# Expert-phase start: split refill of the first gate/up slot, and a later token list transpose and count on PE and DVE

A Trainium2 kernel in raw Bass, reviewed for correctness before it was run.

## The reference

~~~python
import jax, jax.numpy as jnp
from jax import lax
import numpy as np
D_MODEL = 1024
BATCH = 1
SEQ = 512
DEPTH = 1
D_MIX = D_MODEL
EPS = 1e-6
GLA_HEADS = 4
GLA_DK = D_MODEL // 32
GLA_DV = D_MODEL // 16
GLA_QK = GLA_HEADS * GLA_DK
GLA_W = GLA_HEADS * GLA_DV
GLA_RANK = 16
GLA_TAU = 16.0
GLA_CHUNK = 64
FNET_GROUPS = 4
FNET_DG = D_MODEL // 16
FNET_W = FNET_GROUPS * FNET_DG
MLA_HEADS = 8
MLA_NOPE = D_MODEL // 16
MLA_ROPE = D_MODEL // 32
MLA_V = D_MODEL // 16
MLA_Q_RANK = D_MODEL // 4
MLA_KV_RANK = D_MODEL // 8
MLA_W = MLA_HEADS * MLA_V
ROPE_THETA = 10000.0
Q_BLOCK = 128
IN_SPLITS = (GLA_QK, GLA_QK, GLA_W, GLA_W, GLA_RANK, GLA_RANK, FNET_W, MLA_Q_RANK, MLA_KV_RANK, MLA_ROPE)
IN_WIDTH = GLA_QK * 2 + GLA_W * 2 + GLA_RANK * 2 + FNET_W + MLA_Q_RANK + MLA_KV_RANK + MLA_ROPE
N_GROUPS = 4
EXPERTS_PER_GROUP = 8
N_EXPERTS = N_GROUPS * EXPERTS_PER_GROUP
TOP_K = 2
D_EXPERT = D_MODEL // 4
kernel_name = "hybrid_gla_fnet_mla_hmoe_encoder"
def rms_norm(x, g):
    xf = x.astype(jnp.float32)
    y = xf * lax.rsqrt(jnp.mean(xf * xf, axis=-1, keepdims=True) + EPS)
    return (y * g.astype(jnp.float32)).astype(x.dtype)
def rope_tables(positions):
    inv = 1.0 / (ROPE_THETA ** (jnp.arange(0, MLA_ROPE, 2, dtype=jnp.float32) / MLA_ROPE))
    ang = positions.astype(jnp.float32)[..., None] * inv
    return jnp.cos(ang), jnp.sin(ang)
def apply_rope(x, cos, sin):
    x1, x2 = jnp.split(x.astype(jnp.float32), 2, axis=-1)
    return jnp.concatenate([x1 * cos - x2 * sin, x1 * sin + x2 * cos], axis=-1).astype(x.dtype)
def gla_direction(q, k, v, log_a, inclusive):
    B, S, H, dk = q.shape
    dv = v.shape[-1]
    C = GLA_CHUNK
    N = S // C
    f32 = jnp.float32
    qc = q.astype(f32).reshape(B, N, C, H, dk)
    kc = k.astype(f32).reshape(B, N, C, H, dk)
    vc = v.astype(f32).reshape(B, N, C, H, dv)
    b = jnp.cumsum(log_a.reshape(B, N, C, H, dk), axis=2)
    b_last = b[:, :, -1]
    q_dec = qc * jnp.exp(b)
    k_inv = kc * jnp.exp(-b)
    k_end = kc * jnp.exp(b_last[:, :, None] - b)
    mask = jnp.tril(jnp.ones((C, C), dtype=bool), 0 if inclusive else -1)
    att = jnp.where(mask, jnp.einsum('bnihd,bnjhd->bnhij', q_dec, k_inv), 0.0)
    o_intra = jnp.einsum('bnhij,bnjhv->bnihv', att, vc)
    kv = jnp.einsum('bnjhd,bnjhv->nbhdv', k_end, vc)
    decay = jnp.exp(b_last).transpose(1, 0, 2, 3)
    def step(state, inp):
        kv_n, dec_n = inp
        return dec_n[..., None] * state + kv_n, state
    _, s_prev = lax.scan(step, jnp.zeros((B, H, dk, dv), f32), (kv, decay))
    o_inter = jnp.einsum('bnihd,nbhdv->bnihv', q_dec, s_prev)
    return (o_intra + o_inter).reshape(B, S, H, dv)
def gla_mixer(q, k, v, g, a_f, a_b, wa_f, ba_f, wa_b, ba_b, norm_g):
    B, S, _ = q.shape
    qh = q.reshape(B, S, GLA_HEADS, GLA_DK) * (GLA_DK ** -0.5)
    kh = k.reshape(B, S, GLA_HEADS, GLA_DK)
    vh = v.reshape(B, S, GLA_HEADS, GLA_DV)
    log_af = (jax.nn.log_sigmoid((a_f @ wa_f + ba_f).astype(jnp.float32)) / GLA_TAU).reshape(B, S, GLA_HEADS, GLA_DK)
    log_ab = (jax.nn.log_sigmoid((a_b @ wa_b + ba_b).astype(jnp.float32)) / GLA_TAU).reshape(B, S, GLA_HEADS, GLA_DK)
    o_f = gla_direction(qh, kh, vh, log_af, True)
    o_b = jnp.flip(gla_direction(jnp.flip(qh, 1), jnp.flip(kh, 1), jnp.flip(vh, 1), jnp.flip(log_ab, 1), False), 1)
    o = rms_norm(o_f + o_b, norm_g).reshape(B, S, GLA_W)
    return (o * jax.nn.silu(g.astype(jnp.float32))).astype(q.dtype)
def fnet_mixer(u, w_mix):
    B, S, _ = u.shape
    uf = u.astype(jnp.float32).reshape(B, S, FNET_GROUPS, FNET_DG)
    f = jnp.fft.fft2(uf, axes=(1, 3), norm='ortho').real
    y = jnp.einsum('bsgc,gcd->bsgd', f, w_mix.astype(jnp.float32))
    return y.reshape(B, S, FNET_W).astype(u.dtype)
def mla_mixer(c_q, c_kv, k_r, cos, sin, q_norm_g, w_uq, kv_norm_g, w_ukv):
    B, S, _ = c_q.shape
    q = (rms_norm(c_q, q_norm_g) @ w_uq).reshape(B, S, MLA_HEADS, MLA_NOPE + MLA_ROPE)
    q_nope = q[..., :MLA_NOPE]
    q_rope = apply_rope(q[..., MLA_NOPE:], cos[:, :, None], sin[:, :, None])
    kv = (rms_norm(c_kv, kv_norm_g) @ w_ukv).reshape(B, S, MLA_HEADS, MLA_NOPE + MLA_V)
    k_nope = kv[..., :MLA_NOPE]
    v = kv[..., MLA_NOPE:]
    k_rope = apply_rope(k_r, cos, sin)
    scale = (MLA_NOPE + MLA_ROPE) ** -0.5
    nb = S // Q_BLOCK
    qn_blocks = q_nope.reshape(B, nb, Q_BLOCK, MLA_HEADS, MLA_NOPE).transpose(1, 0, 2, 3, 4)
    qr_blocks = q_rope.reshape(B, nb, Q_BLOCK, MLA_HEADS, MLA_ROPE).transpose(1, 0, 2, 3, 4)
    def attend(blk):
        qn, qr = blk
        s = (jnp.einsum('bqhd,bkhd->bhqk', qn, k_nope, preferred_element_type=jnp.float32)
             + jnp.einsum('bqhr,bkr->bhqk', qr, k_rope, preferred_element_type=jnp.float32)) * scale
        p = jax.nn.softmax(s, axis=-1)
        return jnp.einsum('bhqk,bkhv->bqhv', p.astype(v.dtype), v)
    o = lax.map(attend, (qn_blocks, qr_blocks))
    return o.transpose(1, 0, 2, 3, 4).reshape(B, S, MLA_W)
def hier_moe(h, w_rg, b_rg, w_re, b_re, w_gate, w_up, w_down):
    B, S, D = h.shape
    t = h.reshape(B * S, D)
    f32 = jnp.float32
    grp_p = jax.nn.softmax((t @ w_rg + b_rg).astype(f32), axis=-1)
    grp_w, grp_idx = lax.top_k(grp_p, 1)
    exp_logits = (t @ w_re + b_re).astype(f32).reshape(-1, N_GROUPS, EXPERTS_PER_GROUP)
    in_grp = jnp.einsum('tg,tge->te', jax.nn.one_hot(grp_idx[:, 0], N_GROUPS, dtype=f32), exp_logits)
    e_w, e_idx = lax.top_k(jax.nn.softmax(in_grp, axis=-1), TOP_K)
    e_w = e_w / jnp.sum(e_w, axis=-1, keepdims=True)
    expert_id = grp_idx * EXPERTS_PER_GROUP + e_idx
    combine = jnp.sum(jax.nn.one_hot(expert_id, N_EXPERTS, dtype=f32) * (grp_w * e_w)[..., None], axis=1)
    y = jnp.zeros(t.shape, f32)
    for e in range(N_EXPERTS):
        he = jax.nn.silu(t @ w_gate[e]) * (t @ w_up[e])
        y = y + combine[:, e:e + 1] * (he @ w_down[e]).astype(f32)
    return y.reshape(B, S, D).astype(h.dtype)
def setup_inputs(seed: int = 0) -> dict:
    key = jax.random.key(seed)
    ks = jax.random.split(key, 32)
    nrm = lambda k, shape, s: jax.random.normal(k, shape, jnp.float32) * s
    gain = lambda k, shape: 1.0 + 0.02 * jax.random.normal(k, shape, jnp.float32)
    L = DEPTH
    x = jax.random.normal(ks[0], (BATCH, SEQ, D_MODEL), jnp.float32)
    positions = (jnp.arange(SEQ, dtype=jnp.int32)[None, :]
                 + jax.random.randint(ks[1], (BATCH, 1), 0, 1024, dtype=jnp.int32))
    return {
        "x": x,
        "positions": positions,
        "norm1_g": gain(ks[2], (L, D_MODEL)),
        "w_in": nrm(ks[3], (L, D_MODEL, IN_WIDTH), D_MODEL ** -0.5),
        "gla_wa_f": nrm(ks[4], (L, GLA_RANK, GLA_QK), GLA_RANK ** -0.5),
        "gla_ba_f": nrm(ks[5], (L, GLA_QK), 0.1),
        "gla_wa_b": nrm(ks[6], (L, GLA_RANK, GLA_QK), GLA_RANK ** -0.5),
        "gla_ba_b": nrm(ks[7], (L, GLA_QK), 0.1),
        "gla_norm_g": gain(ks[8], (L, GLA_DV)),
        "fnet_w": nrm(ks[9], (L, FNET_GROUPS, FNET_DG, FNET_DG), FNET_DG ** -0.5),
        "mla_q_norm_g": gain(ks[10], (L, MLA_Q_RANK)),
        "mla_w_uq": nrm(ks[11], (L, MLA_Q_RANK, MLA_HEADS * (MLA_NOPE + MLA_ROPE)), MLA_Q_RANK ** -0.5),
        "mla_kv_norm_g": gain(ks[12], (L, MLA_KV_RANK)),
        "mla_w_ukv": nrm(ks[13], (L, MLA_KV_RANK, MLA_HEADS * (MLA_NOPE + MLA_V)), MLA_KV_RANK ** -0.5),
        "w_out": nrm(ks[14], (L, D_MIX, D_MODEL), D_MIX ** -0.5),
        "norm2_g": gain(ks[15], (L, D_MODEL)),
        "moe_w_rg": nrm(ks[16], (L, D_MODEL, N_GROUPS), D_MODEL ** -0.5),
        "moe_b_rg": nrm(ks[17], (L, N_GROUPS), 0.01),
        "moe_w_re": nrm(ks[18], (L, D_MODEL, N_EXPERTS), D_MODEL ** -0.5),
        "moe_b_re": nrm(ks[19], (L, N_EXPERTS), 0.01),
        "moe_w_gate": nrm(ks[20], (L, N_EXPERTS, D_MODEL, D_EXPERT), D_MODEL ** -0.5),
        "moe_w_up": nrm(ks[21], (L, N_EXPERTS, D_MODEL, D_EXPERT), D_MODEL ** -0.5),
        "moe_w_down": nrm(ks[22], (L, N_EXPERTS, D_EXPERT, D_MODEL), D_EXPERT ** -0.5),
        "final_norm_g": gain(ks[23], (D_MODEL,)),
    }
def reference(x, positions, norm1_g, w_in, gla_wa_f, gla_ba_f, gla_wa_b, gla_ba_b, gla_norm_g, fnet_w,
              mla_q_norm_g, mla_w_uq, mla_kv_norm_g, mla_w_ukv, w_out, norm2_g, moe_w_rg, moe_b_rg,
              moe_w_re, moe_b_re, moe_w_gate, moe_w_up, moe_w_down, final_norm_g):
    cos, sin = rope_tables(positions)
    split_at = [int(i) for i in np.cumsum(IN_SPLITS)[:-1]]
    for l in range(DEPTH):
        xn = rms_norm(x, norm1_g[l])
        proj = xn @ w_in[l]
        gq, gk, gv, gg, gaf, gab, fu, cq, ckv, kr = jnp.split(proj, split_at, axis=-1)
        o_gla = gla_mixer(gq, gk, gv, gg, gaf, gab, gla_wa_f[l], gla_ba_f[l], gla_wa_b[l], gla_ba_b[l], gla_norm_g[l])
        o_fnet = fnet_mixer(fu, fnet_w[l])
        o_mla = mla_mixer(cq, ckv, kr, cos, sin, mla_q_norm_g[l], mla_w_uq[l], mla_kv_norm_g[l], mla_w_ukv[l])
        x = x + jnp.concatenate([o_gla, o_fnet, o_mla], axis=-1) @ w_out[l]
        x = x + hier_moe(rms_norm(x, norm2_g[l]), moe_w_rg[l], moe_b_rg[l], moe_w_re[l], moe_b_re[l],
                         moe_w_gate[l], moe_w_up[l], moe_w_down[l])
    return rms_norm(x, final_norm_g)
_drawn_inputs = setup_inputs
def setup_inputs(seed=0):
    import zlib
    import numpy as np
    out = dict(_drawn_inputs(seed))
    spreads = {}
    factors = {'gla_ba_b': 3.368,
     'gla_norm_g': 37.336,
     'mla_q_norm_g': 5.451,
     'mla_kv_norm_g': 8.0,
     'moe_b_rg': 52.168,
     'moe_b_re': 30.048,
     'final_norm_g': 8.45,
     'gla_wa_f': 3.16,
     'gla_ba_f': 6.002,
     'gla_wa_b': 3.155,
     'norm2_g': 8.0}
    for name, (base, spread) in spreads.items():
        noise = np.random.default_rng([zlib.crc32(name.encode()), seed]).standard_normal(out[name].shape)
        drawn = base * np.exp(spread * noise) if base else spread * noise
        out[name] = __import__('jax').numpy.asarray(drawn.astype(out[name].dtype))
    for name, factor in factors.items():
        out[name] = (out[name] * factor).astype(out[name].dtype)
    return out
~~~

## The kernel before

This version passed the check below.

Parts that the change does not touch are left out, as marked.

~~~python
from contextlib import ExitStack
import numpy as np
import concourse.bass as bass
from concourse import mybir
F32 = mybir.dt.float32
I32 = mybir.dt.int32
ALU = mybir.AluOpType
ACT = mybir.ActivationFunctionType
AX = mybir.AxisListType.X
P = 128
D = 1024
S = 512
T = S // P
C = D // P
EPS = 1e-6
GQ, GK, GV, GG, GA, FU, CQ, CKV, KR, W_IN = 0, 128, 256, 512, 768, 800, 1056, 1312, 1440, 1472
GH, GDK, GDV, TAU, CHUNK = 4, 32, 64, 16.0, 64
NCH = S // CHUNK
FREQ = S // 2 + 1
MH, NOPE, ROPE, MV = 8, 64, 32, 64
QD = NOPE + ROPE
HALF = ROPE // 2
NG, EPG, NE, DE = 4, 8, 32, 256
BLOCK = 64
RING = 4
FIRST = RING + 3
PAIRS = NE // 2
EARLY, MIX_TURN = 3, 8
OVB = S // BLOCK
STACK, ONE_UP, SMALL = 65, 65 + NG + NE, 65 + NG + NE + 2 * BLOCK
LIST_EVEN = PAIRS * S
EMPTY = 4096.0
NBIG = -1.0e30
MAGIC = 12582912.0
TWO_PI_PARTS = (6.28125, 0.0019350051879882812, 3.019916e-07, -1.9551e-11)
def psum_plan():
    plan, fills, frees = {}, [0] * 8, [0] * 8
    def use(key, bank, readers=1, fill=1):
        fills[bank] += fill
        before = frees[bank]
# ... lines 41 to 43 left out
    def ring(key, readers=1):
        use(key, turn[0] % 8, readers)
        turn[0] += 1
    for c in range(C):
# ... lines 48 to 84 left out
        ring(("qrT", half), readers=4)
    for i in range(4):
        ring(("AB", i))
    for i in range(EARLY):
        use(("S", i), i % 3)
    for t in range(T):
        use(("fy", t), (3, 4, 5, 7)[t])
    for kind, i in attention_order():
        if kind == "S":
            if i >= EARLY:
                use(("S", i), i % 3)
        elif kind == "mT":
            use(("mT", i), (3, 4, 5, 7)[i])
        elif kind == "PT":
            use(("PT", i), 3 + i % 3)
        elif kind == "AV" and i % 2 == 0:
            use(("O", i // 2), 6 + i // 2 % 2, fill=0)
    turn[0] = 0
    def late(key):
        use(key, 2 + turn[0] % 6)
        turn[0] += 1
    for step in OUT_ORDER:
        if step[0] == "T":
            late(("x2T", step[1], 0))
            late(("x2T", step[1], 1))
        elif step[0] in ("out", "Lf", "L", "pos"):
            late(step)
    use(("ids", 1), 6)
    use(("ids", 2), 7)
    use("count", 5)
    use("listT", 2)
    return plan, fills, frees
TO_LAST = [("out", 0, 0), ("out", 0, 1), ("out", 1, 0), ("T", 0), ("norm", 0), ("out", 1, 1), ("Lf", 0),
           ("out", 2, 0), ("L", 0), ("T", 1), ("norm", 1), ("out", 2, 1), ("Lf", 1), ("pos", 0), ("T", 2), ("norm", 2),
           ("L", 1), ("out", 3, 0), ("pos", 1), ("Lf", 2), ("L", 2)]
OUT_ORDER = TO_LAST + [("out", 3, 1), ("pos", 2), ("rest", 3, 1), ("pick", 0, 0), ("T", 3), ("pick", 0, 1), ("Lf", 3),
                       ("L", 3), ("pos", 3), ("pick", 1, 0), ("pick", 1, 1), ("pick", 2, 0), ("newest", 3),
                       ("pick", 2, 1), ("pick", 3, 0), ("pick", 3, 1)]
SIDE_ORDER = TO_LAST + [("pos", 2), ("out", 3, 1), ("T", 3), ("norm", 3), ("Lf", 3), ("L", 3), ("pos", 3)]
def attention_order():
    steps = []
    for i in range(T * MH + 5):
        if i < T * MH:
            steps.append(("S", i))
        if i == MIX_TURN:
            steps += [("mT", c) for c in range(4)]
        if i >= 8 and i % 4 == 0:
            if i >= T * MH:
                steps.append(("pre", i // 4 - MH))
            steps.append(("AV", (i - 8) // 4))
        if 0 <= i - 3 < T * MH:
            steps.append(("PT", i - 3))
    return steps + [("pre", 2)]
def attention_item(i):
    pair, half, tile, u = i // 8, i // 4 % 2, i // 2 % 2, i % 2
    return 2 * half + tile, 2 * pair + u, i // 4 % 2, tile, u
def shape_constants():
    k = np.arange(S)
    ang = 2.0 * np.pi * ((k[:, None] * k[None, :]) % S) / S
    dft = np.stack([np.cos(ang), np.sin(ang)])[:, :, 0:FREQ] / np.sqrt(S)
    k = np.arange(64)
# ... lines 146 to 167 left out
    rank = np.tile(np.arange(NE) - 100.0, (P, 1))
    return {"c_rank": rank.astype(f), "c_ident": np.eye(P, dtype=f), "c_dft": dft.astype(f), "c_chan": chan.astype(f),
            "c_mask": mask.astype(np.int32), "c_tri": tri.astype(f), "c_small": small.astype(f)}
def encoder_kernel(nc, d, out):
    ctx = ExitStack()
    with ctx:
        def sb(name, shape, dt=F32):
            return ctx.enter_context(nc.sbuf_tensor(name, shape, dt))
        def sem(name):
            return ctx.enter_context(nc.semaphore(name))
        PLAN, FILLS, FREES = psum_plan()
# ... lines 179 to 181 left out
        w_out_v = d["w_out"][0].rearrange("(c p) n -> p c n", c=C)
        w_gate_v = d["moe_w_gate"][0].rearrange("e (p c) n -> e p (c n)", c=C)
        w_up_v = d["moe_w_up"][0].rearrange("e (p c) n -> e p (c n)", c=C)
        w_down_v = d["moe_w_down"][0].rearrange("e (p c) n -> e p (c n)", c=2)
        x2_d = nc.dram_tensor("x_scratch", (S, D), F32, kind="Internal").ap()
        list_d = nc.dram_tensor("list_scratch", (NE * S, 2), F32, kind="Internal").ap()
        y_d = nc.dram_tensor("y_scratch", (2 * S, D), F32, kind="Internal").ap()
        y_rows = y_d.rearrange("t (h n) -> (t h) n", h=2)
        X = sb("X", [P, T, D])
        MIX = sb("MIX", [P, T, D])
        XT = sb("XT", [P, C * S])
        WO = sb("WO", [P, C * D])
        EW = sb("EW", [P, RING, 3, C * DE])
        G = sb("G", [P, 5632])
# ... lines 196 to 236 left out
        AB = view(WO, 4096, (2, 2, S))
# ... lines 238 to 245 left out
        V = view(ew01, 8192, (T, MH * MV))
# ... lines 247 to 292 left out
        Y = view(G, 2560, (2, 512))
# ... lines 294 to 304 left out
        tail_sq = ri[:, 2 * T:2 * T + 1]
        gu_at = [EW[:, s, 0:2].rearrange("p w n -> p (w n)") for s in range(RING)]
        gu_at += [MIX[:, :, :].rearrange("p t n -> p (t n)"), WO[:, 0:2 * C * DE], XT[:, 0:2 * C * DE]]
        dn_at = [EW[:, s, 2] for s in range(RING)] + [WO[:, 2 * C * DE:3 * C * DE], G[:, 0:C * DE],
                                                      X[:, 0:2, :].rearrange("p t n -> p (t n)")]
        sc_at = view(G, 2432, (T, 32))
# ... lines 311 to 323 left out
        banks = [ctx.enter_context(nc.psum_tensor(f"bank{b}", [P, 512], F32)) for b in range(8)]
# ... lines 325 to 363 left out
        keep_ready = sem("keep_ready")
        norm_ready = sem("norm_ready")
        av_done = sem("av_done")
        x3_ready = sem("x3_ready")
        ov_tmp = sem("ov_tmp")
        held_done = sem("held_done")
        SQ2, SQ3 = T + 2 * T + GH, 3 * T + 2 * T + GH
        neg_max = sem("neg_max")
        wr_scaled = sem("wr_scaled")
        x2_stored = sem("x2_stored")
        logit_ready = sem("logit_ready")
        rexp_ready = sem("rexp_ready")
        picks_ready = sem("picks_ready")
        dest_ready = sem("dest_ready")
        list_filled = sem("list_filled")
        fill_ready = sem("fill_ready")
        scattered = sem("scattered")
        list_loaded = sem("list_loaded")
        idx_ready = sem("idx_ready")
        nmax_ready = sem("nmax_ready")
        weights_ready = sem("weights_ready")
        xg_landed = [sem(f"xg_landed{s}") for s in range(2)]
        sel_ready = sem("sel_ready")
        sel4_ready = sem("sel4_ready")
        row_ready = sem("row_ready")
        early_idx = sem("early_idx")
        xg_scaled = sem("xg_scaled")
        pick_done = sem("pick_done")
        picked = sem("picked")
        first_half = sem("first_half")
        wout_read = sem("wout_read")
        gu_landed = [sem(f"gu_landed{s}") for s in range(FIRST)]
        dn_landed = [sem(f"dn_landed{s}") for s in range(FIRST)]
        xe_full = sem("xe_full")
        xe_ready = sem("xe_ready")
        gu_full = sem("gu_full")
        silu_done = sem("silu_done")
        hg_ready = sem("hg_ready")
        hT_full = sem("hT_full")
        hT_ready = sem("hT_ready")
        y_full = sem("y_full")
        y_ready = sem("y_ready")
        y_stored = [sem(f"y_stored{s}") for s in range(2)]
        ov_w = sem("ov_w")
        ov_list = sem("ov_list")
        ov_idx = sem("ov_idx")
        ov_x = sem("ov_x")
        ov_sc = sem("ov_sc")
        ov_xt = sem("ov_xt")
        ov_xc = sem("ov_xc")
        ov_gu = sem("ov_gu")
        ov_silu = sem("ov_silu")
        ov_hg = sem("ov_hg")
        ov_hT = sem("ov_hT")
        ov_hc = sem("ov_hc")
        ov_y = sem("ov_y")
        ov_yc = sem("ov_yc")
        ov_stored = sem("ov_stored")
        moe_done = sem("moe_done")
        zero_ready = sem("zero_ready")
        y_zeroed = sem("y_zeroed")
# ... lines 425 to 461 left out
        N_CONSTS = 13
        block = ctx.enter_context(nc.Block())
        @block.sync
        def _(sp):
# ... lines 466 to 474 left out
            for g in range(0, P, 32):
                sp.dma_start(wa[g:g + 16, 0, :], d["gla_wa_f"][0]).then_inc(gate_w_landed, 16)
                sp.dma_start(wa[g + 16:g + 32, 1, :], d["gla_wa_b"][0]).then_inc(gate_w_landed, 16)
            for dst, src in ((ba[:, 0:1], d["gla_ba_f"].rearrange("l n -> n l")),
                             (ba[:, 1:2], d["gla_ba_b"].rearrange("l n -> n l")),
                             (gainq[:, :], d["mla_q_norm_g"][0].rearrange("(p c) -> p c", c=2)),
# ... lines 481 to 489 left out
                             (rbias[:, NG:], d["moe_b_re"][0].partition_broadcast(P))):
                sp.dma_start(dst, src).then_inc(consts_landed, 16)
            sp.dma_start(w_uq, d["mla_w_uq"][0].rearrange("(p c) n -> p c n", c=2)).then_inc(mla_w_landed, 16)
            sp.dma_start(w_ukv.rearrange("p a b -> p (a b)"), d["mla_w_ukv"][0]).then_inc(mla_w_landed, 16)
# ... lines 494 to 515 left out
            sp.dma_start(w_out_sb[:, C // 2:], w_out_v[:, C // 2:]).then_inc(wout_landed, 16)
            def load_gate_up(place, e):
                one = isinstance(e, int)
                for w, src in enumerate((w_gate_v, w_up_v)):
                    sp.dma_start(gu_at[place][:, w * C * DE:(w + 1) * C * DE],
                                 src[e] if one else src[e].rearrange("e p n -> p (e n)")).then_inc(gu_landed[place], 16)
            def load_down(place, e):
                one = isinstance(e, int)
                sp.dma_start(dn_at[place],
                             w_down_v[e] if one else w_down_v[e].rearrange("e p n -> p (e n)")).then_inc(dn_landed[place], 16)
            for half in range(2):
                drained(sp, ("qrT", half))
            load_gate_up(2, 2)
            load_down(2, 2)
            load_down(3, 3)
            for c in range(4):
                drained(sp, ("mT", c))
            sp.wait_ge(y_zeroed, 16 * 2 * T)
            load_gate_up(RING, RING)
            for t in range(T):
                drained(sp, ("O", t))
            load_gate_up(3, 3)
            for s in (0, 1):
                load_gate_up(s, s)
                load_down(s, s)
            load_down(RING + 1, RING + 1)
            for t in range(T):
                if t == T - 1:
                    for w, src in enumerate((w_gate_v, w_up_v)):
                        sp.wait_ge(wout_read, w + 1)
                        sp.dma_start(gu_at[RING + 1][:, w * C * DE:(w + 1) * C * DE],
                                     src[RING + 1]).then_inc(gu_landed[RING + 1], 16)
                    sp.wait_ge(wout_read, 3)
                    load_down(RING, RING)
                for n in range(2):
                    drained(sp, ("out", t, n))
                sp.dma_start(x2_d[t * P:(t + 1) * P, :], X[:, t, :]).then_inc(x2_stored, 16)
            for t in range(T):
                drained(sp, ("Lf", t))
            load_gate_up(RING + 2, RING + 2)
            sp.wait_ge(pick_done, 2)
            sp.wait_ge(x2_stored, 16 * T)
            load_down(RING + 2, RING + 2)
            sp.wait_ge(gu_full, 1)
            load_gate_up(0, FIRST)
            sp.wait_ge(gu_full, 2)
            load_gate_up(1, FIRST + 1)
            sp.wait_ge(y_full, 1)
            load_down(0, FIRST)
            for e in range(FIRST + 2, NE - 2):
                sp.wait_ge(gu_full, e - FIRST + 1)
                load_gate_up(e % FIRST, e)
                sp.wait_ge(y_full, e - FIRST)
                load_down((e - 1) % FIRST, e - 1)
            sp.wait_ge(y_full, NE - FIRST - 2)
            load_down((NE - 3) % FIRST, NE - 3)
            sp.wait_ge(gu_full, NE - FIRST - 1)
            load_gate_up((NE - 2) % FIRST, NE - 2)
            sp.wait_ge(y_full, NE - FIRST - 1)
            load_down((NE - 2) % FIRST, NE - 2)
            sp.wait_ge(gu_full, NE - FIRST)
            load_gate_up((NE - 1) % FIRST, NE - 1)
            sp.wait_ge(y_full, NE - FIRST)
            load_down((NE - 1) % FIRST, NE - 1)
            sp.wait_ge(xe_full, NE)
            sp.wait_ge(y_full, NE - RING)
            for t in range(T - 1):
                sp.dma_start(X[:, t, :], x2_d[t * P:(t + 1) * P, :]).then_inc(x_back[t], 16)
            sp.wait_ge(nmax_ready, 1)
            with sp.If(sp.value_load(nmax[0:1, 0:1]) > BLOCK):
                sp.wait_ge(y_full, NE)
                for odd in range(2):
                    seen = odd * PAIRS * OVB
                    rows0 = odd * LIST_EVEN
                    with sp.Fori(0, PAIRS) as a:
                        with sp.Fori(0, OVB) as k:
                            for q in range(2):
                                sp.wait_ge(held_done, a * (OVB * 3) + k * 3 + (seen * 3 + 1))
                                sp.dma_start(ovl[q * BLOCK:(q + 1) * BLOCK, 0:2],
                                             list_d[bass.ds(a * S + k * BLOCK + rows0, BLOCK), :]).then_inc(ov_list, 16)
                            for w, src in enumerate((w_gate_v, w_up_v)):
                                sp.wait_ge(ov_y, a * OVB + k + (seen + 1))
                                sp.dma_start(EW[:, 0, w],
                                             src[bass.ds(a * 2 + odd, 1)].rearrange("e p n -> p (e n)")).then_inc(ov_w, 16)
                            sp.dma_start(EW[:, 0, 2],
                                         w_down_v[bass.ds(a * 2 + odd, 1)].rearrange("e p n -> p (e n)")).then_inc(ov_w, 16)
# ... lines 602 to 616 left out
        def _(pe):
# ... lines 618 to 765 left out
            for dd in range(2):
                for n in range(1, NCH) if dd == 0 else range(NCH - 1):
                    t, u = n // 2, n % 2
                    for h in range(GH):
# ... lines 770 to 808 left out
            def out_part(t, n, first, last):
                ps = open_bank(("out", t, n)) if first == 0 else banks[PLAN[("out", t, n)][0]]
                for c in range(first, last):
                    mm = pe.matmul(ps[:, :], xnT[:, c, t * P:(t + 1) * P], w_out_sb[:, c, n * 512:(n + 1) * 512],
                                   start=(c == 0), stop=(c == C - 1))
                    if (t, n) == (T - 1, 1) and c in (1, 3, 5):
                        mm.then_inc(wout_read, 1)
                if last == C:
                    close_bank(mm, ("out", t, n))
            for kind, i in attention_order():
# ... lines 819 to 821 left out
                elif kind == "pre":
# ... lines 823 to 827 left out
                    elif i == 1:
                        out_part(0, 0, 2, 4)
                    else:
                        out_part(0, 1, 0, 4)
                elif kind == "mT":
# ... lines 833 to 840 left out
                elif kind == "PT":
# ... lines 842 to 845 left out
                    close_bank(mm, ("PT", i))
                else:
                    hp, half = i // 2, i % 2
                    if half == 0:
# ... lines 850 to 862 left out
            for step in OUT_ORDER:
                kind, t = step[0:2]
                if kind == "out":
                    out_part(t, step[2], 4 if t == 0 else 0, 6 if step[2:] == (1,) and t == T - 1 else C)
                elif kind == "rest":
                    out_part(t, step[2], 6, C)
# ... lines 869 to 890 left out
                elif kind == "pick":
# ... lines 892 to 894 left out
                    drained(pe, ("out", t, 1))
                    if t == 0 and n == 0:
                        for i in range(T * MH - 3, T * MH):
                            drained(pe, ("S", i))
                    if t == 0 and n == 1:
                        pe.wait_ge(squares_ready, SQ2 + 2 * T)
                    mm = pe.matmul(banks[n][:, :], sel0[:, t].rearrange("p e s -> p (e s)"),
# ... lines 902 to 904 left out
                elif kind in ("pos", "newest"):
                    ps = open_bank(step) if kind == "pos" else banks[PLAN[("pos", t)][0]]
                    if t < T - 1 or kind == "newest":
                        pe.wait_ge(picks_ready, t + 1)
                    earlier, own = range(t), [t]
                    for u in [*earlier, *own] if t < T - 1 else earlier if kind == "pos" else own:
                        mm = pe.matmul(ps[:, 0:NE], tri[:, 1 if u < t else 0, :], mska[:, u, :],
                                       start=(u == 0), stop=(u == t))
                        if u == t:
# ... lines 914 to 927 left out
            for half in range(2):
                tokens(0, half).then_inc(xe_full, 1)
            def counts():
                ps = open_bank("count")
                for u in range(T):
                    mm = pe.matmul(ps[:, 0:NE], tri[:, 1, :], mska[:, u, :], start=(u == 0), stop=(u == T - 1))
                close_bank(mm, "count")
            def gate_up(place, par, first=0, last=C):
                bank = banks[2 + par]
                wv = gu_at[place].rearrange("p (w c n) -> p w c n", w=2, c=C)
                for c in range(first, last):
                    for m in range(2):
                        mm = pe.matmul(bank[BLOCK * m:BLOCK * (m + 1), 0:2 * P].rearrange("p (w n) -> p w n", w=2),
                                       xeT[:, c, par * BLOCK:(par + 1) * BLOCK],
                                       wv[:, :, c, m:DE:2], start=(c == 0), stop=(c == C - 1))
                return mm
            def transpose_h(par):
                return pe.transpose(banks[6 + par][:, 0:P], hg[:, par], ident[:, :])
            def down(place, par):
                bank = banks[4 + par]
                wv = dn_at[place].rearrange("p (c n) -> p c n", c=2)
                for m in range(2):
                    for q in range(2):
                        mm = pe.matmul(bank[BLOCK * q:BLOCK * (q + 1), :], hT[:, par, m, :],
                                       wv[:, m, q * 512:(q + 1) * 512], start=(m == 0), stop=(m == 1))
                return mm
            def next_tokens(pair, half):
                pe.wait_ge(xg_scaled, pair)
                if pair > 1 or half:
                    pe.wait_ge(xe_ready, 2 * pair - 2 + half)
                tokens(pair, half).then_inc(xe_full, 1)
            def expert(e):
                par, (place, loads) = e % 2, place_of(e)
                if e == NE - 3:
                    for half in range(2):
                        next_tokens(PAIRS - 1, half)
                if e == NE - 1:
                    last_x(1)
                if e >= NE - 2:
                    last_down(e - 1)
                pe.wait_ge(gu_landed[place], loads * 32)
                if e == 0:
                    pe.wait_ge(first_half, 1)
                    gate_up(place, par, 0, C // 2)
                pe.wait_ge(xe_ready, e + 1 - par if e else 1)
                if e >= 2:
                    pe.wait_ge(hg_ready, e - 1)
                if e == 2:
                    drained(pe, "listT")
                gate_up(place, par, 0 if e else C // 2).then_inc(gu_full, 1)
                if e == 0:
                    token_numbers(2)
                    counts()
                if e == 1:
                    last_down(0)
                    pe.wait_ge(list_loaded, 32)
                    pe.wait_ge(hg_ready, 1)
                    ps = open_bank("listT")
                    pe.transpose(ps[:, 0:NE], lst[:, 0::2], ident[0:NE, 0:NE])
                    close_bank(pe.transpose(ps[:, NE:2 * NE], lst[:, 1::2], ident[0:NE, 0:NE]), "listT")
                if par == 1 and e < NE - 3:
                    for half in range(2):
                        next_tokens((e + 1) // 2, half)
                if e == 2:
                    drained(pe, "count")
                if e == NE - 2:
                    pe.wait_ge(slots_ready, 2)
                    last_x(0)
                if e == NE - 1:
                    pe.wait_ge(y_ready, e)
                    held_rows(T - 1, 0, False)
                if 2 <= e < NE - 2:
                    last_down(e - 1)
                pe.wait_ge(hg_ready, e + 1)
                if e < 2:
                    drained(pe, ("ids", e + 1))
                else:
                    pe.wait_ge(hT_ready, e - 1)
                transpose_h(par).then_inc(hT_full, 1)
                if e == NE - 3:
                    pe.wait_ge(xe_ready, NE - 1)
                    pe.wait_ge(onehot_ready, 2 * T)
                    for i in range(2):
                        for t in range(T):
                            mm = pe.transpose(banks[i][:, t * P:(t + 1) * P],
                                              onehot_held[i][:, t].rearrange("p d s -> p (d s)"), ident[:, :])
                        mm.then_inc(slots_full, 1)
# ... lines 1015 to 1025 left out
            def last_down(e):
                place, loads = place_of(e)
                pe.wait_ge(dn_landed[place], loads * 16)
                pe.wait_ge(hT_ready, e + 1)
                if e >= 2:
                    pe.wait_ge(y_ready, e - 1)
                down(place, e % 2).then_inc(y_full, 1)
            def place_of(e):
                return e % FIRST, e // FIRST + 1
            for t in range(T):
                drained(pe, ("pos", t))
# ... lines 1037 to 1042 left out
            with pe.If(pe.value_load(nmax[0:1, 0:1]) > BLOCK):
                pe.wait_ge(y_ready, NE)
                pe.nop().then_inc(ov_y, 1)
                with pe.Fori(0, NE * OVB) as n:
# ... lines 1047 to 1051 left out
                    pe.wait_ge(ov_xc, n * 2 + 2)
                    gate_up(0, 0).then_inc(ov_gu, 1)
                    pe.wait_ge(ov_hg, n + 1)
                    transpose_h(0).then_inc(ov_hT, 1)
# ... lines 1056 to 1083 left out
        def _(act):
# ... lines 1085 to 1088 left out
            act.dma_start(gain1[:, :], d["norm1_g"][0].rearrange("(p c) -> p c", c=C)).then_inc(first_landed, 16)
            def root_guess(dst, src):
                norms[0] += 1
                act.wait_ge(var_ready, norms[0])
                link(act.activation(dst, src, ACT.Ln))
                act.activation(dst, dst, ACT.Exp, scale=-0.5).then_inc(guess_ready, 1)
            act.preload_act_table_set("natural_log_exp_and_others")
# ... lines 1096 to 1174 left out
            for i in (0, 2):
                ps = filled(act, ("AB", i))
                act.activation(AB[:, i // 2, i % 2, FREQ:], ps[:, S - FREQ:0:-1], ACT.Copy,
                               scale=1.0 if i < 2 else -1.0)
                free_bank(act.activation(AB[:, i // 2, i % 2, 0:FREQ], ps[:, 0:FREQ], ACT.Copy), ("AB", i))
            def copy_fy(t):
# ... lines 1181 to 1208 left out
            for step in SIDE_ORDER:
# ... lines 1210 to 1223 left out
                elif kind == "Lf":
                    ps = filled(act, step)
                    if t >= 2:
                        act.wait_ge(bank_full[PLAN[("L", t - 2)][0]], PLAN[("L", t - 2)][1])
                    else:
                        act.wait_ge(list_filled, 32)
                    free_bank(act.activation(lf[t % 2], ps[:, 0:P], ACT.Copy), step)
# ... lines 1231 to 1247 left out
            def expert(e):
                act.wait_ge(gu_full, e + 1)
                if e >= 2:
                    act.wait_ge(hg_ready, e - 1)
                act.activation(hs[:, e % 2], banks[2 + e % 2][:, 0:P], ACT.Silu).then_inc(silu_done, 1)
            def copy_tokens(pair):
                act.wait_ge(xe_full, 2 * pair + 2)
                copy_half(1).then_inc(xe_ready, 1)
# ... lines 1256 to 1282 left out
            def square_sum(n):
                act.wait_ge(sum_full, T + n)
                act.activation(sqj[:, 0:512], banks[sum_bank(T - 1)[n]][:, :], ACT.Square,
                               accum_out=stat[:, 48 + T - 1:48 + T] if n == 0 else tail_sq).then_inc(squares_ready, 1)
                act.wait_ge(squares_ready, SQ3 + T + n)
            for t in range(T - 1):
# ... lines 1289 to 1297 left out
        def _(dve):
# ... lines 1299 to 1399 left out
            for dd in range(2):
                ps = [filled(dve, ("kv", dd, odd)) for odd in range(2)]
                order = range(NCH - 1) if dd == 0 else range(NCH - 1, 0, -1)
                for i, n in enumerate(order):
                    to = n + 1 if dd == 0 else n - 1
                    kv = ps[n % 2][:, n // 2 * GDV:(n // 2 + 1) * GDV]
                    if i == 0:
                        ins = dve.tensor_copy(state[:, dd, to, :], kv)
                    else:
                        ins = dve.scalar_tensor_tensor(state[:, dd, to, :], state[:, dd, n, :], dec[:, dd, n:n + 1], kv,
                                                       ALU.mult, ALU.add)
                    if i < NCH - 3:
                        link(ins)
                    else:
                        free_bank(ins, ("kv", dd, n % 2))
                        drained(dve, ("kv", dd, n % 2))
# ... lines 1416 to 1451 left out
            for i in (1, 3):
                ps = filled(dve, ("AB", i))
                dve.tensor_scalar(AB[:, i // 2, i % 2, FREQ:], ps[:, S - FREQ:0:-1], 1.0 if i < 2 else -1.0, None, ALU.mult)
                free_bank(dve.tensor_copy(AB[:, i // 2, i % 2, 0:FREQ], ps[:, 0:FREQ]), ("AB", i))
            def row_max(i):
# ... lines 1457 to 1466 left out
            for i in range(T * MH + 6):
# ... lines 1468 to 1475 left out
                tq = (i - 13) // MH
                if i >= 13 and (i - 13) % MH == 0:
                    ps = banks[PLAN[("O", tq)][0]]
                    dve.wait_ge(av_done, 2 * tq + 2)
# ... lines 1480 to 1494 left out
            for step in SIDE_ORDER:
# ... lines 1496 to 1526 left out
                elif kind == "pos":
# ... lines 1528 to 1543 left out
                    if t < T - 2:
                        link(weights(t))
            def copy_tokens(pair):
                dve.wait_ge(xe_full, 2 * pair + 1)
                dve.tensor_tensor(xeT[:, 0:4], banks[0][:, :].rearrange("p (j s) -> p j s", j=4),
                                  gain2[:, 0:4].unsqueeze(2).to_broadcast([P, 4, P]),
                                  ALU.mult).then_inc(xe_ready if pair else first_half, 1)
            dve.wait_ge(pick_done, 1)
            dve.wait_ge(x2_stored, 16 * T)
            dve.tensor_copy(xg[0][:, 0:512], banks[0][:, :]).then_inc(picked, 1)
            held_w = nm[:, 0:4 * T].rearrange("p (t e r) -> p t e r", e=2, r=2)
            for pair in (1, 2):
# ... lines 1556 to 1560 left out
                if pair == 1:
                    copy_tokens(0)
                    link(weights(T - 2))
                    link(weights(T - 1))
# ... lines 1565 to 1575 left out
            def gated(e):
                dve.wait_ge(silu_done, e + 1)
                if e >= 2:
                    dve.wait_ge(hT_full, e - 1)
                dve.tensor_tensor(hg[:, e % 2], hs[:, e % 2], banks[2 + e % 2][:, P:2 * P], ALU.mult).then_inc(hg_ready, 1)
            def copy_h(e):
                dve.wait_ge(hT_full, e + 1)
# ... lines 1583 to 1595 left out
            def read_list():
                ps = filled(dve, "listT")
                link(dve.tensor_copy(lv[:, 2], ps[:, 0:NE]))
                dve.tensor_scalar(sidx[:, :], lv[:, 2], 2.0, small[:, 40:41], ALU.mult, ALU.add).then_inc(idx_ready, 1)
                link(dve.tensor_scalar(lv[:, 0], lv[:, 2], float(S + 1), -float(S), ALU.is_ge, ALU.mult))
                for q in range(2):
                    rows = slice(q * BLOCK, (q + 1) * BLOCK)
                    pairs = slice(q * PAIRS + 3, (q + 1) * PAIRS)
                    dve.scalar_tensor_tensor(gidx[rows, 3:PAIRS], lv[rows, 2, pairs], -1.0, lv[rows, 0, pairs],
                                             ALU.add, ALU.add).then_inc(idx_ready, 1)
                link(dve.tensor_copy(rslot[0:BLOCK, 3:PAIRS], ps[0:BLOCK, NE + 3:NE + PAIRS]))
                free_bank(dve.tensor_copy(rslot[BLOCK:P, 3:PAIRS], ps[BLOCK:P, NE + PAIRS + 3:2 * NE]), "listT")
                drained(dve, "listT")
            def held_slots(i):
                for t in range(T):
                    dve.tensor_scalar(onehot_held[i][:, t], slot_no[:, i].unsqueeze(1).to_broadcast([P, 2, BLOCK]),
                                      pos1[:, t, NE - 2 + i:NE - 1 + i], w_held[:, t, i:i + 1],
                                      ALU.is_equal, ALU.mult).then_inc(onehot_ready, 1)
            def diagonals():
                for t in range(1, T):
                    dve.tensor_scalar(diag_w1[:, t], ident[:, :], wts[:, t, 1:2], None, ALU.mult).then_inc(diag_ready, 1)
                dve.tensor_scalar(diag_w0, ident[:, :], wts[:, T - 1, 0:1], None, ALU.mult).then_inc(diag_ready, 1)
            for e in range(NE):
                if e >= NE - 2:
                    copy_y(e - 1)
                gated(e)
                if e % 2 == 1 and 1 < e < NE - 2:
                    copy_tokens((e + 1) // 2)
                if 1 <= e < NE - 2:
                    copy_y(e - 1)
                if e == 1:
                    read_list()
                    copy_tokens(1)
                copy_h(e)
                if e == 1:
                    most()
                if NE - 6 <= e < NE - 4:
                    held_slots(e - (NE - 6))
                if e == NE - 4:
                    diagonals()
                if e == 0:
                    scale_tokens(1)
                elif e % 2 == 1 and (e + 3) // 2 < PAIRS:
                    scale_tokens((e + 3) // 2)
            copy_y(NE - 1)
            dve.wait_ge(nmax_ready, 1)
            with dve.If(dve.value_load(nmax[0:1, 0:1]) > BLOCK):
                with dve.Fori(0, NE * OVB) as n:
                    dve.wait_ge(ov_list, n * 32 + 32)
                    dve.tensor_scalar(ovl[:, 2:3], ovl[:, 0:1], float(S + 1), -float(S), ALU.is_ge, ALU.mult).then_inc(ov_tmp, 1)
                    dve.tensor_scalar(ov_s[:, :], ovl[:, 0:1], 2.0, small[:, 40:41], ALU.mult, ALU.add).then_inc(ov_idx, 1)
                    dve.wait_ge(ov_tmp, n + 1)
                    dve.scalar_tensor_tensor(ov_g[:, :], ovl[:, 0:1], -1.0, ovl[:, 2:3], ALU.add, ALU.add).then_inc(ov_idx, 1)
                    dve.wait_ge(ov_x, n * 16 + 16)
                    dve.tensor_scalar(ovx, ovx, ovl[:, 1:2], None, ALU.mult).then_inc(ov_sc, 1)
                    dve.wait_ge(ov_silu, n + 1)
                    dve.tensor_tensor(hg[:, 0], hs[:, 0], banks[2][:, P:2 * P], ALU.mult).then_inc(ov_hg, 1)
                    dve.wait_ge(ov_hT, n + 1)
                    dve.tensor_copy(hT[:, 0].rearrange("p m s -> p (m s)"), banks[6][:, 0:P]).then_inc(ov_hc, 1)
                    dve.wait_ge(ov_y, n + 2)
                    dve.tensor_copy(Y[:, 0], banks[4][:, :]).then_inc(ov_yc, 1)
            def mean_square(t):
                dve.wait_ge(squares_ready, SQ3 + t + 1)
                variance(stat[:, 52 + t:53 + t], stat[:, 48 + t:49 + t], D)
                dve.wait_ge(var_ready, norms[0])
# ... lines 1661 to 1716 left out
        def _(pool):
# ... lines 1718 to 1778 left out
            def gather(pair):
                pool.wait_ge(*((pick_done, 2) if pair == 1 else (xe_full, 2 * pair - 2)))
                pool.indirect_dma_start(xg[pair % 2], None, x2_d,
                                        bass.IndirectOffsetOnAxis(ap=gidx[:, pair:pair + 1], axis=0),
# ... lines 1783 to 1789 left out
            for e in range(NE - 2):
                scatter(e)
                if e % 2 == 0 and e // 2 + 3 < PAIRS:
                    gather(e // 2 + 3)
            pool.wait_ge(nmax_ready, 1)
# ... lines 1795 to 1815 left out
_INS = ["x", "positions", "norm1_g", "w_in", "gla_wa_f", "gla_ba_f", "gla_wa_b", "gla_ba_b", "gla_norm_g", "fnet_w",
        "mla_q_norm_g", "mla_w_uq", "mla_kv_norm_g", "mla_w_ukv", "w_out", "norm2_g", "moe_w_rg", "moe_b_rg",
        "moe_w_re", "moe_b_re", "moe_w_gate", "moe_w_up", "moe_w_down", "final_norm_g"]
def kernel(**inputs):
# ... lines 1820 to 1827 left out
    for name, a in given.items():
        arrays[f"in_{name}"] = a
        aps[name] = nc.dram_tensor(f"in_{name}", a.shape, _mybir.dt.from_np(a.dtype), kind="ExternalInput").ap()
    out = nc.dram_tensor("out_0", (1, S, D), F32, kind="ExternalOutput").ap()
# ... lines 1832 to 1834 left out
~~~

## The change

The change shortens the start of the expert loop. The refill of weight slot 0 with expert 7's gate and up matrices is split into two contraction halves, so the first half can be fetched as soon as expert 0's first four chunks have been multiplied (`gu_half`). The token-list transpose and its DVE read move from expert 1 to expert 2 and from bank 2 to bank 3. The expert counts and the `most()` reduction move to expert 2 as well, so the first two experts are not held up by this bookkeeping.

~~~diff
--- before.py
+++ after.py
@@ -111,9 +111,9 @@
             late(step)
     use(("ids", 1), 6)
     use(("ids", 2), 7)
     use("count", 5)
-    use("listT", 2)
+    use("listT", 3)
     return plan, fills, frees
 TO_LAST = [("out", 0, 0), ("out", 0, 1), ("out", 1, 0), ("T", 0), ("norm", 0), ("out", 1, 1), ("Lf", 0),
            ("out", 2, 0), ("L", 0), ("T", 1), ("norm", 1), ("out", 2, 1), ("Lf", 1), ("pos", 0), ("T", 2), ("norm", 2),
            ("L", 1), ("out", 3, 0), ("pos", 1), ("Lf", 2), ("L", 2)]
@@ -390,8 +390,9 @@
         xg_scaled = sem("xg_scaled")
         pick_done = sem("pick_done")
         picked = sem("picked")
         first_half = sem("first_half")
+        gu_half = sem("gu_half")
         wout_read = sem("wout_read")
         gu_landed = [sem(f"gu_landed{s}") for s in range(FIRST)]
         dn_landed = [sem(f"dn_landed{s}") for s in range(FIRST)]
         xe_full = sem("xe_full")
@@ -555,10 +556,14 @@
             load_gate_up(RING + 2, RING + 2)
             sp.wait_ge(pick_done, 2)
             sp.wait_ge(x2_stored, 16 * T)
             load_down(RING + 2, RING + 2)
-            sp.wait_ge(gu_full, 1)
-            load_gate_up(0, FIRST)
+            half = C * DE // 2
+            for part in range(2):
+                sp.wait_ge(*((gu_half, 1) if part == 0 else (gu_full, 1)))
+                for w, src in enumerate((w_gate_v, w_up_v)):
+                    sp.dma_start(gu_at[0][:, (2 * w + part) * half:(2 * w + part + 1) * half],
+                                 src[FIRST][:, part * half:(part + 1) * half]).then_inc(gu_landed[0], 16)
             sp.wait_ge(gu_full, 2)
             load_gate_up(1, FIRST + 1)
             sp.wait_ge(y_full, 1)
             load_down(0, FIRST)
@@ -964,25 +969,27 @@
                 if e == NE - 1:
                     last_x(1)
                 if e >= NE - 2:
                     last_down(e - 1)
-                pe.wait_ge(gu_landed[place], loads * 32)
+                pe.wait_ge(gu_landed[place], loads * 32 + (32 if place == 0 and loads > 1 else 0))
                 if e == 0:
                     pe.wait_ge(first_half, 1)
-                    gate_up(place, par, 0, C // 2)
+                    gate_up(place, par, 0, C // 2).then_inc(gu_half, 1)
+                if e == 2:
+                    counts()
                 pe.wait_ge(xe_ready, e + 1 - par if e else 1)
                 if e >= 2:
                     pe.wait_ge(hg_ready, e - 1)
-                if e == 2:
+                if e == 3:
                     drained(pe, "listT")
                 gate_up(place, par, 0 if e else C // 2).then_inc(gu_full, 1)
                 if e == 0:
                     token_numbers(2)
-                    counts()
                 if e == 1:
                     last_down(0)
+                if e == 2:
                     pe.wait_ge(list_loaded, 32)
-                    pe.wait_ge(hg_ready, 1)
+                    pe.wait_ge(hg_ready, 2)
                     ps = open_bank("listT")
                     pe.transpose(ps[:, 0:NE], lst[:, 0::2], ident[0:NE, 0:NE])
                     close_bank(pe.transpose(ps[:, NE:2 * NE], lst[:, 1::2], ident[0:NE, 0:NE]), "listT")
                 if par == 1 and e < NE - 3:
@@ -1623,12 +1630,13 @@
                     copy_tokens((e + 1) // 2)
                 if 1 <= e < NE - 2:
                     copy_y(e - 1)
                 if e == 1:
+                    copy_tokens(1)
+                if e == 2:
                     read_list()
-                    copy_tokens(1)
                 copy_h(e)
-                if e == 1:
+                if e == 2:
                     most()
                 if NE - 6 <= e < NE - 4:
                     held_slots(e - (NE - 6))
                 if e == NE - 4:
~~~

## The check

The check is the build for the chip, then a run in the instruction-level simulator with its race detector on. The run must end, and the outputs must be finite and agree with the reference within bounds. The ways it can end:

A. it passes
B. a data race: two accesses to the same memory (SBUF, PSUM or DRAM) that nothing orders, a PSUM bank conflict among them
C. a semaphore race: a wait that different increments can meet, or an increment or clear that is not ordered with a wait and can change what the wait sees
D. deadlock or hang: instructions wait on each other for ever, whether the build finds the cycle, the simulator stops, or the run times out
E. NaN or inf turns up in an output or on the way
F. wrong values: finite, but they differ from the reference by more than the check allows
G. a read of memory that was never written or still holds another tile's data, or an access out of bounds
H. the build refuses the kernel: no space, an operand or instruction that the hardware rules do not allow, or a check of the builder such as low-precision accumulation
I. the chip stops the program with an error

## The review, before the run

**Split refill of slot 0: ranges.** `half = C * DE // 2` is 1024 elements, which is chunks 0..3 of one matrix. Part 0 writes `[0:1024]` and `[2048:3072]` of `gu_at[0]`. These are exactly what `gate_up(place, par, 0, C // 2)` reads. Part 1 writes the other two quarters after `gu_full` reaches 1. The source slice `src[FIRST][:, part * half:(part + 1) * half]` has the same `(c n)` layout.

`gu_half` rides on the last matmul of the first half. The Trainium skill's page "TensorE: Matmul & The Clock Gate" says matmuls complete in program order, so this increment covers all the earlier reads. The second-half matmuls read `wv[:, :, c, m:DE:2]` with c in 4..7, which interleaves with part 0's writes but never touches the same bytes. Only a detector that compared bounding ranges would object.

**`gu_landed[0]` counts.** The first load gives 32. The refill is four DMAs, so the total is 96. Each later load adds 32. The wait is 32 at e=0, 2*32+32=96 at e=7, 128 at e=14 and 192 at e=28, which all match. The refill's increments cannot start until PE has passed the first wait. Other slots keep `loads * 32`.

**listT in bank 3.** PE waits `hg_ready` 2 before opening it, so DVE has finished with expert 1's gate/up result, and the ACT Silu read came before that. `gate_up` of e=3 is the next writer of bank 3, and `drained(pe, "listT")` now stands at e=3. These agree.

**Late index list.** `scatter(0)` and `gather(3)` now wait longer for `idx_ready`. `copy_y(0)` and `copy_y(1)` fill the two Y places without needing an earlier store. The first `scale_tokens` that should need the gathered rows is pair 3, at e=3. No cycle appears here.

**Tokens of pair 1.** `copy_tokens(1)` stays at DVE e=1, and PE's `next_tokens(1, …)` at e=1 feeds it. The `xe_ready` 3 that e=2 needs is reachable.

**count in bank 5: the least trusted place.** `counts()` now runs at the start of PE's e=2. The line `if e == 2: drained(pe, "count")` was not moved. It still comes before `last_down(1)`, which writes bank 5, and before `transpose_h(par).then_inc(hT_full, 1)` of e=2. PE's order at e=2 is:
1. `counts()`
2. `gate_up(2)`
3. the listT transposes
4. wait for count to be drained
5. `last_down(1)`, which raises `y_full` to 2
6. `transpose_h`, which raises `hT_full` to 3

The body of `most()` is left out. The counts feed `nmax`, and its old place at DVE e=1 matched the PE drain at e=2, so it is almost certainly the reader that frees "count". DVE's order at e=2 is now:
1. `gated(2)`
2. `copy_y(1)`
3. `read_list()`
4. `copy_h(2)`
5. `most()`

`copy_h(2)` does `dve.wait_ge(hT_full, e + 1)`, so it needs `hT_full` 3. PE raises that only after the drain of count. `copy_y(1)` stops even earlier if it waits for `y_full` 2, because `last_down(1)` is also behind the drain.

So PE waits for `most()`, while `most()` sits behind DVE waits that only PE's later instructions can meet. In the old code `counts()` ran at e=0 and `most()` after `copy_h(1)`, so DVE could free bank 5 before PE reached its drain at e=2. ACT, Pool and SP then stall behind these two.

The conclusion falls only if some hidden ACT line drains "count". Nothing visible suggests that, and the diff does not touch ACT.

**Other risks.** `mska` and `tri` are read later than before; an alias in the hidden views could race, but nothing shown says so. The extra semaphore and the plan change look legal. Numerics are unchanged.

Chances: A 6%, B 4%, C 1%, D 86%, E 0.5%, F 1%, G 0.5%, H 0.5%, I 0.5%.

Forecast: D

## The result

The version deadlocked.

~~~text
DeadlockException: Deadlock detected!
simulate(): machine quiescent with 13 timeline(s) still parked — deadlock:
  core 0 I-1743: parked on SemWait { wait: SyncWait { sync_type: semaphore, id: 113, ant_name: Some("bank_free5"), wait_mode: sem_ge_imm, wait_value: Some(27), wait_reg: None }, receive_overhead_ns: 12 }
  core 0 I-185: parked on SemWait { wait: SyncWait { sync_type: semaphore, id: 211, ant_name: Some("y_full"), wait_mode: sem_ge_imm, wait_value: Some(2), wait_reg: None }, receive_overhead_ns: 0 }
  core 0 I-3384: parked on SemWait { wait: SyncWait { sync_type: semaphore, id: 206, ant_name: Some("gu_full"), wait_mode: sem_ge_imm, wait_value: Some(4), wait_reg: None }, receive_overhead_ns: 4 }
  core 0 I-4385: parked on SemWait { wait: SyncWait { sync_type: semaphore, id: 211, ant_name: Some("y_full"), wait_mode: sem_ge_imm, wait_value: Some(2), wait_reg: None }, receive_overhead_ns: 7 }
  core 0 I-4387: parked on DeviceAcquire { device: Engine { engine: DVE, component: WAIT_STAGE }, role: OTHER, parts: DeviceParts { mask: 65535, mode: 0 } }
  core 0 I-4389: parked on DeviceAcquire { device: Engine { engine: DVE, component: WAIT_STAGE }, role: OTHER, parts: DeviceParts { mask: 65535, mode: 0 } }
  core 0 I-4390: parked on DeviceAcquire { device: Engine { engine: DVE, component: WAIT_STAGE }, role: OTHER, parts: DeviceParts { mask: 65535, mode: 0 } }
  core 0 I-4392: parked on DeviceAcquire { device: Engine { engine: DVE, component: WAIT_STAGE }, role: OTHER, parts: DeviceParts { mask: 65535, mode: 0 } }
  core 0 I-4393: parked on DeviceAcquire { device: Engine { engine: DVE, component: WAIT_STAGE }, role: OTHER, parts: DeviceParts { mask: 65535, mode: 0 } }
  core 0 I-4394: parked on DeviceAcquire { device: Engine { engine: DVE, component: WAIT_STAGE }, role: OTHER, parts: DeviceParts { mask: 65535, mode: 0 } }
  core 0 I-4396: parked on DeviceAcquire { device: Engine { engine: DVE, component: WAIT_STAGE }, role: OTHER, parts: DeviceParts { mask: 65535, mode: 0 } }
  core 0 I-4399: parked on DeviceAcquire { device: Engine { engine: DVE, component: WAIT_STAGE }, role: OTHER, parts: DeviceParts { mask: 65535, mode: 0 } }
  core 0 I-5006: parked on SemWait { wait: SyncWait { sync_type: semaphore, id: 175, ant_name: Some("idx_ready"), wait_mode: sem_ge_imm, wait_value: Some(3), wait_reg: None }, receive_overhead_ns: 8 }
  Core 0: PE waits for DVE, DVE waits for PE.
  The program has branches, so an instruction said to be still to come may never run.
[cut]
~~~

## The repair

A later version passed the same check. Against the failing version:

~~~diff
--- before.py
+++ after.py
@@ -1629,19 +1629,19 @@
                 if e % 2 == 1 and 1 < e < NE - 2:
                     copy_tokens((e + 1) // 2)
                 if 1 <= e < NE - 2:
                     copy_y(e - 1)
                 if e == 1:
                     copy_tokens(1)
                 if e == 2:
                     read_list()
                 copy_h(e)
-                if e == 2:
+                if e == 1:
                     most()
                 if NE - 6 <= e < NE - 4:
                     held_slots(e - (NE - 6))
                 if e == NE - 4:
                     diagonals()
                 if e == 0:
                     scale_tokens(1)
                 elif e % 2 == 1 and (e + 3) // 2 < PAIRS:
                     scale_tokens((e + 3) // 2)
~~~

## Why

**The fault.** The change moved `most()` on DVE from expert 1 to expert 2, with `if e == 2:` after `copy_h(e)`. PE kept `if e == 2: drained(pe, "count")` where it stood, ahead of `last_down(e - 1)` and `transpose_h(par).then_inc(hT_full, 1)` of the same trip. The body of `most()` is left out. The run and the repair together show it as the DVE step that lets bank 5 go.

**Code order on PE, trip e = 2:** `counts()`, then `gate_up` (raises `gu_full` to 3), then the two listT transposes, then the count drain, then `last_down(1)` (raises `y_full` to 2), then `transpose_h` (raises `hT_full` to 3).

**Code order on DVE, trip e = 2:** `gated(2)`, `copy_y(1)`, `read_list()`, `copy_h(2)`, `most()`.

The holder of bank 5, `most()`, is last on DVE. The waiter on PE, the drain, stands before both increments that DVE needs to get there. PE therefore waits for `most()`, and DVE, stopped at `copy_y(1)`, waits for `last_down(1)`.

**The message.**
- `bank_free5` at 27 is PE at the count drain. "count" is the last use that the plan gives bank 5. PE was already past `counts()`, because the other waits show `gu_full` at 3.
- I-4385 on `y_full` 2, listed with eight instructions queued for the DVE wait stage, fits `copy_y(1)`. Only `last_down(0)` had run, so `y_full` was 1.
- The other `y_full` 2 fits SP at its loop's e = 9: `sp.wait_ge(y_full, e - FIRST)` is 9 − 7. SP had passed `gu_full` 3 just before.
- `gu_full` 4 fits ACT's `expert(3)`.
- `idx_ready` 3 fits Pool: `read_list()` gives three increments and sits behind `copy_y(1)`.

The last four are victims or the DVE half of the cycle. The tool sums it up as "PE waits for DVE, DVE waits for PE."

**The repair.** One line changes: `most()` goes back to `if e == 1:`. DVE now reaches it after `copy_h(1)`, which needs `hT_full` 2 from PE's trip 1. `most()` then needs `counts()`, which stands in PE's trip 2 after the `gu_landed` wait and ahead of that trip's waits on `xe_ready` and `hg_ready`. Bank 5 is freed, PE passes the drain, and `last_down(1)` lets `copy_y(1)` go on. The cycle is gone, so this is a cure. The drain itself remains, and it must: `down` writes `banks[4 + par]`, which is bank 5 for expert 1, so the counts have to be read first.

**Not involved.** The repair leaves these as they were: the split refill with `gu_half`, the extra 32 in the `gu_landed` wait, listT in bank 3 with its drain at e = 3, `read_list()` at e = 2, and `counts()` at e = 2. The later version passed with all of them. Moving `counts()` to expert 2 while `most()` stays at expert 1 thus did no harm in that version. Moving `most()` alone, with `counts()` still at e = 0, should close the same cycle (not run).

**Not settled.** The value 27 cannot be counted from the printed parts of the plan. The bodies of `most()` and `copy_y` are not shown. `copy_h(2)` would also have blocked, needing `hT_full` 3, but DVE never reached it.

## On a chip

It would hang a chip too: the waits form a true cycle between two in-order instruction streams. The Trainium skill's page "Debugging Trainium Hangs" lists an unsatisfiable set of semaphore waits as a cause of kernel hangs, and describes the execute then ending in `NRT_TIMEOUT` or status 1204. The cycle itself rests on the code and the simulator's message; no chip run is shown.

## The review in hindsight

The review named both the cause and the letter. The deciding step was to ask which line had stayed behind: "The line `if e == 2: drained(pe, "count")` was not moved." It then wrote out the order of PE and DVE within trip 2 and saw that `most()` lay behind waits that only later PE instructions could meet.

It closed the gap left by the hidden body of `most()` by comparing the old placement with PE's drain. It also said what would overturn the conclusion, a hidden drain of "count" on ACT.

It worked the cycle through `copy_h(2)` first and gave `copy_y(1)` conditionally as the earlier stop. The run showed the latter, `y_full` 2.

One small step could not be checked in the printed code: that `copy_y(0)` and `copy_y(1)` need no earlier store, since the body of `copy_y` is left out. The passing version, with `read_list()` still behind `copy_y(1)`, fits it. Nothing in the forecast depended on it.

## What to carry to other kernels

When a step that frees a bank is moved later on one engine, find the wait for that free on the other engine. Write both engines' orders for that trip side by side. If the freeing step now sits behind a wait that can be met only by an increment after the other engine's drain, the two deadlock, even though every count is right. Moving both the producer and the consumer of a bank later, as here, does not by itself keep the order sound while the drain that waits for the consumer stays put.
